# A change to a kernel

A Trainium2 kernel in Tile. Each change is traced through the code before it is run; then its result is given, and at the end why.

## The inputs

From the reference program:

~~~python
D_MODEL = 1024
BATCH = 1
SEQ = 2048
DEPTH = 1
DEC_BATCH = 8
DEC_SEQ = 4
PAST_LEN = 16384
PAGE_SIZE = 128
D_MIX = D_MODEL
W_A = D_MIX // 2
W_B = D_MIX - W_A
H_A = 8
HD_A = W_A // H_A
CONV_W = 4
LRU_C = 8.0
S5_GROUP = 16
G_B = W_B // S5_GROUP
N_S5 = 64
D_FF = 4 * D_MODEL
ALPHA = (2.0 * DEPTH) ** 0.25
BETA = (8.0 * DEPTH) ** -0.25
LN_EPS = 1e-5
kernel_name = "hymba_rglru_s5_deepnorm_adaln_step"
~~~

The reference program's inputs, by name, type and shape:

~~~text
x_prompt: float32 [1, 2048, 1024]
x_sample: float32 [8, 4, 1024]
state_conv: float32 [1, 8, 3, 512]
state_rglru_h: float32 [1, 8, 512]
state_s5_re: float32 [1, 8, 32, 64]
state_s5_im: float32 [1, 8, 32, 64]
c_prompt: float32 [1, 1024]
c_sample: float32 [8, 1024]
ada_w: float32 [1, 1024, 6144]
ada_b: float32 [1, 6144]
in_proj: float32 [1, 1024, 1536]
conv_w: float32 [1, 4, 512]
conv_b: float32 [1, 512]
rg_wr: float32 [1, 8, 64, 64]
rg_br: float32 [1, 8, 64]
rg_wi: float32 [1, 8, 64, 64]
rg_bi: float32 [1, 8, 64]
rg_lam: float32 [1, 512]
s5_a_re: float32 [1, 32, 64]
s5_a_im: float32 [1, 32, 64]
s5_log_dt: float32 [1, 32]
s5_b_re: float32 [1, 32, 64, 16]
s5_b_im: float32 [1, 32, 64, 16]
s5_c_re: float32 [1, 32, 16, 64]
s5_c_im: float32 [1, 32, 16, 64]
s5_d: float32 [1, 32, 16]
glu_w: float32 [1, 512, 512]
glu_b: float32 [1, 512]
out_proj: float32 [1, 1024, 1024]
ln1_g: float32 [1, 1024]
ln1_b: float32 [1, 1024]
mlp_w1: float32 [1, 1024, 4096]
mlp_b1: float32 [1, 4096]
mlp_w2: float32 [1, 4096, 1024]
mlp_b2: float32 [1, 1024]
ln2_g: float32 [1, 1024]
ln2_b: float32 [1, 1024]
~~~

## The kernel

This version passes the check below. Parts that the changes do not touch are left out, as marked.

~~~python
import math
from contextlib import ExitStack
import concourse.bass as bass
import concourse.tile as tile
from concourse import mybir
from concourse.masks import make_identity
from concourse._compat import with_exitstack
F32 = mybir.dt.float32
F32R = mybir.dt.float32r
I32 = mybir.dt.int32
AF = mybir.ActivationFunctionType
ALU = mybir.AluOpType
PSUM = bass.MemoryType.PSUM
DRAM = bass.MemoryType.DRAM
P = 128
D = 1024
KD = D // P
TP = 2048
NS, JS = 8, 4
TS = NS * JS
T = TP + TS
FF = 4096
G, NST, KC = 32, 64, 16
L = 8
NCH = TP // L
NC2 = NCH + 2 * NS
ALPHA = 2.0 ** 0.25
EPS = 1e-5
MAGIC = 12582912.0
@with_exitstack
def trunk(ctx: ExitStack, tc: tile.TileContext, *args):
# ... lines 32 to 35 left out
    V, S, Q, PE, SP = nc.vector, nc.scalar, nc.gpsimd, nc.tensor, nc.sync
    def tt(eng, out, in0, in1, op):
        return eng.tensor_tensor(out=out, in0=in0, in1=in1, op=op)
    def mul(eng, out, x, y):
        return tt(eng, out, x, y, ALU.mult)
    def add(eng, out, x, y):
        return tt(eng, out, x, y, ALU.add)
    def sub(eng, out, x, y):
        return tt(eng, out, x, y, ALU.subtract)
    def ts(eng, out, in0, s1, s2=None, op0=ALU.mult, op1=ALU.add):
        if s2 is None:
            eng.tensor_scalar(out, in0, s1, None, op0)
        else:
            eng.tensor_scalar(out, in0, s1, s2, op0, op1)
    def stt(out, in0, s, in1, op0=ALU.mult, op1=ALU.add):
        return V.scalar_tensor_tensor(out, in0, s, in1, op0, op1)
    def act(out, in_, f, **kw):
        return S.activation(out, in_, f, **kw).ins
    def f32(ap):
        return ap.bitcast(F32)
    def after_all(firsts, thens):
        for x in thens:
            for y in firsts:
                tc.add_manual_dep(x, y.name, mybir.DependencyInfo(mybir.DependencyClass.NoSync,
                                                                  mybir.DependencyReason.DATA), reason="table order")
    def split(hi, lo, src, eng):
        act(hi, src, AF.Copy)
        return sub(eng, lo, src, f32(hi))
    cst = ctx.enter_context(tc.tile_pool(name="cst", bufs=1))
    dr = ctx.enter_context(tc.tile_pool(name="dr", bufs=1, space=DRAM))
    def ctile(shape, nm, dt=F32):
        return cst.tile(shape, dt, tag=nm, name=nm)
    def dtile(shape, nm):
        return dr.tile(shape, F32, tag=nm, name=nm)
    Hd = dtile([KD, P, T], "Hd")
    Ud = dtile([4, L, P, NC2], "Ud")
    Yd = dtile([4, L, P, NC2], "Yd")
    Gd = dtile([4, P, T], "Gd")
    Xd = dtile([4, P, T], "Xd")
    Nd = dtile([KD, P, T], "Nd")
    Od = {g: dtile([4, 4, P, 704], f"Od{g}") for g in (1, 2)}
    Cd = dtile([2, 2, KD, P, 348], "Cd")
    BCd = dtile([4, P, 2, 8, P], "BCd")
    Td = dtile([240, 512], "Td")
    ident = ctile([P, P], "ident")
    make_identity(nc, ident)
    rowsA = [("ada_b", 48)]
    rowsB = [("mlp_b1", 32), ("conv_w", 16), ("conv_b", 4), ("rg_br", 4), ("rg_bi", 4), ("rg_lam", 4), ("glu_b", 4),
             ("mlp_b2", 8), ("ln1_g", 8), ("ln1_b", 8)]
    vec = {}
    mods = ctile([P, 48, 9], "mods")
    sc1p = ctile([P, KD, 9], "sc1p")
    cT = ctile([P, KD, 32], "cT")
    V.memset(cT, 0.0)
    sel = ctile([P, 2, 9], "sel")
    for n in range(2):
        add(V, sel[:, n, :], ident[:, 64 * n:64 * n + 9], ident[:, 64 * n + 32:64 * n + 41])
    ada_w = a["ada_w"][0]
    SH1, SC1, G1, SH2, SC2, G2 = [mods[:, 8 * i:8 * i + 8, :] for i in range(6)]
    xp = a["x_prompt"][0]
    xs = a["x_sample"].rearrange("s j d -> (s j) d")
    inw = a["in_proj"][0]
    xst = {}
    def rpool(name, bufs=1):
        return tc.tile_pool(name=name, bufs=bufs, side="right", reuse_waits="tile")
    def lpool(name, bufs=1):
        return tc.tile_pool(name=name, bufs=bufs, reuse_waits="tile")
    def bank(name, bufs=1):
        return tc.tile_pool(name=name, bufs=bufs, space=PSUM, reuse_waits="tile")
    psum = ctx.enter_context(bank("ps"))
    def ptile(shape, tag, nm):
        return psum.tile(shape, F32, tag=tag, name=nm, bufs=2)
    rp = ctx.enter_context(lpool("rp"))
    def raw_tile(nm):
        return rp.tile([P, D], F32, tag="raw", name=nm, bufs=3)
# ... lines 111 to 115 left out
    def wslot(nm, which, pool, bufs=5):
        return pool.tile([P, D], F32R, tag="w" + which, name=which + nm, bufs=bufs)
    def wpair(nm, src, eng, pool, view=None, scale=None, after_ins=None, hi_on_v=False):
        raw = stage[0]("r" + nm)
        with tc.issue_after(after_ins) if after_ins is not None else ExitStack():
            last_pair[0] = SP.dma_start(raw if view is None else view(raw), src).ins
        wh, wl = wslot(nm, "h", pool), wslot(nm, "l", pool)
        if scale is None:
            if hi_on_v:
                V.tensor_copy(wh, raw)
                sub(eng, wl, raw, f32(wh))
            else:
                split(wh, wl, raw, eng)
        else:
            ts(V, wh, raw, scale)
            stt(wl, raw, scale, f32(wh), ALU.mult, ALU.subtract)
        return wh, wl
    def by_k(t):
        return t.rearrange("p (k c) -> p k c", k=KD)
    def ada_load(sec, k, t):
        last_pair[0] = SP.dma_start(t, ada_w[k * P:(k + 1) * P, sec * D:(sec + 1) * D]).ins
        return t
    def ada_mm(pa, k, ws):
        for e, w in enumerate(ws):
            for n in range(2):
                q = 64 * n + 32 * e
                PE.matmul(pa[q:q + 32, :], cT[:, k + e, :], w[:, n * 512:n * 512 + 512], start=(k == 0),
                          stop=(k == KD - 2), tile_position=(0, q))
    def ada_fin(pa, sec):
        sb = raw_tile(f"adasb{sec}")[:, 0:512]
        V.tensor_copy(sb, pa)
        pm = ptile([P, 4, 2, 9], "C", f"pm{sec}")
        for k in range(4):
            PE.matmul(pm[:, k, :], sb[:, k * P:k * P + P], sel, start=True, stop=True)
        add(V, mods[:, sec * 8:sec * 8 + 8, :].rearrange("p (n k) s -> p k n s", n=2), pm,
            vec["ada_b"][:, sec * 8:sec * 8 + 8].rearrange("p (n k) -> p k n", n=2).unsqueeze(3).to_broadcast([P, 4, 2, 9]))
    def load_w(m, eng, pool, after_ins=None):
        wh, wl = wpair(f"win{m}", inw[:, m * P:m * P + P].rearrange("(k p) c -> p k c", p=P), eng, pool, by_k,
                       after_ins=after_ins)
        return by_k(wh), by_k(wl)
    RAW_GATE = (6, 7)
    GLU_BANKS, OUT_BANKS = "AB", "DB"
    def small(nm, n=4):
        return ctile([P, n], nm)
# ... lines 160 to 166 left out
    def rg_consts():
        z = small("z")
        ez = small("ez")
        s0 = small("s0")
        s1 = small("s1")
        lam = vec["rg_lam"]
        ts(V, z, lam, -1.0, None, ALU.mult)
# ... lines 174 to 177 left out
        mul(V, s0, s0, ez)
        mul(V, s1, s0, s0)
        acc = small("spacc")
        ts(V, acc, s1, 2.0 / 19.0, 2.0 / 17.0)
        for d in (15, 13, 11, 9, 7, 5, 3, 1):
            mul(V, acc, acc, s1)
            ts(V, acc, acc, 2.0 / d, None, ALU.add)
        mul(V, acc, acc, s0)
# ... lines 186 to 189 left out
    def rg_tile(rg, nm, tag, dt=F32, bufs=1, w=288):
        return rg.tile([P, 4, w], dt, tag=tag, name=nm, bufs=bufs)
    def rg_weights(rg):
        wgh = rg.tile([P, 2, 4, P], F32R, tag="wgh", name="wgh")
        wgl = rg.tile([P, 2, 4, P], F32R, tag="wgl", name="wgl")
        wgr = rg.tile([P, 2, 4, P], F32, tag="xc", name="wgr", bufs=2)
        Q.memset(wgr, 0.0)
        for g, key in enumerate(("rg_wr", "rg_wi")):
# ... lines 198 to 201 left out
        sct = rg.tile([24, 512], F32, tag="rr", name="sct")
        SP.dma_start(sct, a["state_conv"][0].rearrange("s w f -> (s w) f"))
        sht = rg.tile([8, 512], F32, tag="gi", name="sht")
# ... lines 205 to 209 left out
        xas = rg.tile([P, 4, NS, 7], F32, tag="xas", name="xas")
        V.tensor_copy(xas[:, :, :, 0:3], pst[:, :, 0:24].rearrange("p f (s w) -> p f s w", w=3))
        h0s = rg.tile([P, 4, NS], F32, tag="h0s", name="h0s")
        V.tensor_copy(h0s, pst[:, :, 24:32])
        rgs.update(wgh=wgh, wgl=wgl, xas=xas, h0s=h0s, h=None)
    def rg_conv(rg, pi):
        last = pi == 7
# ... lines 217 to 243 left out
    def rg_gates(rg, pi):
# ... lines 245 to 259 left out
        if pi:
            after_all(rgs[pi - 1]["root"], sig)
        b.update(rr=rr, gi=gi, th=th, sig=sig)
    def rg_scan(rg, pi):
        b = rgs[pi]
# ... lines 265 to 280 left out
        if last:
            a0 = rr[:, :, npr:n].rearrange("p f (s j) -> p f s j", j=JS)[:, :, :, 0]
            b0 = gi[:, :, npr:n].rearrange("p f (s j) -> p f s j", j=JS)[:, :, :, 0]
            t8 = rg.tile([P, 4, NS], F32, tag="t8", name="t8")
# ... lines 285 to 290 left out
        hp = rg.tile([P, 4], F32, tag="hp", name=f"hp{pi}", bufs=2)
# ... lines 292 to 298 left out
        yh = pool.tile([P, 4, 288], F32R, tag="yah", name=f"yah{pi}")
        yl = pool.tile([P, 4, 288], F32R, tag="yal", name=f"yal{pi}")
        split(yh[:, :, :n], yl[:, :, :n], gt[:, :, :n], Q)
        b["ya"] = (yh, yl)
    with lpool("ab") as ab:
        def halves(nm):
            return [(ab.tile([P, 4, 288], F32R, tag="hh", name=f"{nm}h{q}", bufs=4),
                     ab.tile([P, 4, 288], F32R, tag="hl", name=f"{nm}l{q}", bufs=4)) for q in range(2)]
        def proj(w, hs, nt, nm):
            wh, wl = w
            acc = ptile([P, 288], "A", nm)
            for k in range(KD):
                hh, hl = hs[k // 4]
                kk = k % 4
                PE.matmul(acc[:, :nt], wh[:, k, :], hh[:, kk, :nt], start=(k == 0), stop=False)
                PE.matmul(acc[:, :nt], wh[:, k, :], hl[:, kk, :nt], start=False, stop=False)
                PE.matmul(acc[:, :nt], wl[:, k, :], hh[:, kk, :nt], start=False, stop=(k == KD - 1))
            return acc
        def piece(hb):
            return hb * 256, 256 + (TS if hb == 7 else 0)
        u_out = {}
        WX = V, Q, Q, Q
        XB, WB = 4, 4
        def load_x(hb):
            xst[hb] = []
            for i in range(2):
                x = f32(wslot(f"x{hb}_{i}", "lh"[i], wpb))
                with tc.issue_after(u_out[hb - XB] if hb > 4 else last_pair[0]):
                    last_pair[0] = SP.dma_start(x, xp[hb * 256 + i * P:hb * 256 + i * P + P, :]).ins
                xst[hb].append(x)
        def make_h(hb):
            t0, nt = piece(hb)
            hfs = [ab.tile([P, 4, 288], F32, tag="hf", name=f"hf{hb}_{q}", bufs=2) for q in range(2)]
# ... lines 332 to 375 left out
        BARE = 2
        free = iter(["hh", "hl"] * 4)
        def early_tile(nm):
            return ab.tile([P, 4, 288], F32, tag=next(free), name=nm, bufs=4).rearrange("p f t -> p (f t)")[:, 0:D]
# ... lines 380 to 390 left out
        for nm, rows in (("A", rowsA), ("B", rowsB)):
            n = sum(r for _, r in rows)
            rt = ab.tile([P, 4, 288], F32, tag="hf", name="rt" + nm, bufs=2)[:, 0, 0:P]
# ... lines 394 to 399 left out
        def ada_early(sec, tile_):
            pa = ptile([P, 512], "D", f"pa{sec}")
            for k in range(0, KD, 2):
                ada_mm(pa, k, [ada_load(sec, k + e, tile_(f"ada{sec}_{k + e}")) for e in range(2)])
                for _ in range(2):
                    if vjobs:
                        S.dma_start(*vjobs.pop(0))
            return pa
        def vec_fin(nm):
            rt, rows, n = vec.pop(nm)
            ps = ptile([P, P], "C", "vps" + nm)
            PE.transpose(ps[:, :n], rt[:n, :], ident[:n, :n])
            vt = ctile([P, n], "vec" + nm)
            V.tensor_copy(vt, ps[:, :n])
            o = 0
            for key, r in rows:
                vec[key] = vt[:, o:o + r]
                o += r
# ... lines 418 to 435 left out
        def put_u(hb, m, xb, shift=None):
            ncc = 32 + (16 if hb == 7 else 0)
            if shift is not None:
                ts(V, xb[:, :, 0:32], xb[:, :, 0:32], shift, None, ALU.add)
            u_out[hb] = SP.dma_start(Ud[m, :, :, hb * 32:hb * 32 + ncc].rearrange("j p c -> p j c"), xb[:, :, :ncc]).ins
        for hb in range(8):
# ... lines 442 to 449 left out
            for m in range(4):
# ... lines 451 to 456 left out
                else:
                    xb = ab.tile([P, L, 48], F32, tag="stg", name=f"xb{hb}_{m}", bufs=4)
# ... lines 459 to 463 left out
                if hb >= BARE:
                    put_u(hb, m, xb)
            if not hb:
                ada_fin(pa0, 0)
                rg_consts()
        pair, s5_fin = s5r
        def load_h(hb):
            t0, nt = piece(hb)
            hs = halves(f"b{hb}")
            for q in range(2):
                hh, hl = hs[q]
                hf = ab.tile([P, 4, 288], F32, tag="hf", name=f"hg{hb}_{q}", bufs=2)
# ... lines 476 to 491 left out
        RG_AT = 5
        PAIR_U = [2.0 * i for i in range(16)] + [99]
        for hb in range(8):
# ... lines 495 to 503 left out
                gate_ps[0] = lambda nm: ptile([P, 512], "B", nm)
# ... lines 505 to 511 left out
            for m in range(8):
# ... lines 513 to 517 left out
                st = ab.tile([P, 384], F32, tag="stg", name=f"st{hb}_{m}", bufs=4)
# ... lines 519 to 525 left out
                        pa = ptile([P, 512], "D", f"pa{sec}")
# ... lines 527 to 532 left out
    AG = ctile([P, KD], "AG")
    AB = ctile([P, KD, 9], "AB")
# ... lines 535 to 545 left out
    def rstd_of(pool, mv, nm, np_):
        r = pool.tile([P, 1], F32, tag="rstd", name=nm, bufs=2)[:np_]
        v = pool.tile([P, 1], F32, tag="rvar", name=nm + "v", bufs=2)[:np_]
        t = pool.tile([P, 1], F32, tag="rtmp", name=nm + "t", bufs=2)[:np_]
        ts(V, v, mv[:, 1:2], EPS, None, ALU.add)
        V.tensor_scalar(t.bitcast(I32), v.bitcast(I32), 1, None, ALU.arith_shift_right)
        V.tensor_scalar(r.bitcast(I32), t.bitcast(I32), -1.0, 1597463007.0, ALU.mult, ALU.add)
        ts(V, v, v, -0.5, None, ALU.mult)
        for _ in range(3):
            stt(t, r, v, r, ALU.mult, ALU.mult)
            stt(r, t, 1.5, r, ALU.add, ALU.mult)
        return r
    HW = 348
    p5 = []
    last_w = [None]
    groups = [(0, 696, 348), (696, 692, 346), (1388, 660, 346)]
    NCK = FF // P // 2
    h2 = {}
    def h2_tile(pool, nm, gidx, n):
        h2[nm] = [pool.tile([P, 4, n * HW], F32R, tag=f"h2{nm}{x}", name=f"h2{nm}{x}{gidx}") for x in "hl"]
    def affine(x, ks, gidx, on_v=False):
# ... lines 567 to 578 left out
    def sums(ra, rb, w):
        a1, a2, b1, b2 = ra[..., :w], ra[..., w:], rb[..., :w], rb[..., w:]
        sub(V, a1, a2, a1)
        sub(V, a2, b2, a2)
        sub(V, b2, b2, a1)
        sub(V, b1, b1, b2)
    def h2_put(nm, kk, o, x, eng):
        n = x.shape[-1]
        ks = kk if isinstance(kk, int) else slice(*kk)
        split(h2[nm][0][:, ks, o:o + n], h2[nm][1][:, ks, o:o + n], x, eng)
    def first_rows(kk, hs, tile_):
        g0, npr, w = groups[0]
        rr = []
        for h in hs:
            r = tile_(f"nf{kk}_{h}_{len(hs)}")[:, :2 * w]
            last_w[0] = SP.dma_start(r, Nd[4 * h + kk, :, g0:g0 + 2 * w]).ins
            affine(r.unsqueeze(1), (4 * h + kk,), 0, len(hs) == 1)
            rr.append(r)
        return rr
    def first_h(tile_):
        w = groups[0][2]
        for nm, n in (("b1", 1), ("t13", 2), ("t42", 2)):
            h2_tile(p5r, nm, 0, n)
        for kk in range(4):
            ra, rb = first_rows(kk, (0, 1), tile_)
            h2_put("b1", kk, 0, ra[:, :w], Q)
            sums(ra, rb, w)
            h2_put("t13", kk, 0, ra, Q)
            h2_put("t42", kk, 0, rb, V)
    def first_b2(tile_):
        h2_tile(p5[0], "b2", 0, 2)
        for kk in range(4):
            rb, = first_rows(kk, (1,), tile_)
            h2_put("b2", kk, 0, rb, V if kk % 2 else Q)
# ... lines 613 to 623 left out
        SP.dma_start(Bd[0, kk, :, :w], rr[0][:, :w])
        SP.dma_start(Bd[1, kk, :, :n], rr[1])
        sums(rr[0], rr[1], w)
        SP.dma_start(Bd[2, kk, :, :n], rr[0])
        SP.dma_start(Bd[3, kk, :, :n], rr[1])
    def conv_h(gidx, tile_):
        w = groups[gidx][2]
        for i, nm in enumerate(("b1", "b2", "t13", "t42")):
            h2_tile(p5[0] if nm == "b2" else p5r, nm, gidx, 2 if i else 1)
        e = 0
        for nm, i, o in (("b1", 0, 0), ("b2", 1, 0), ("b2", 1, w), ("t42", 3, 0), ("t13", 2, 0), ("t42", 3, w),
                         ("t13", 2, w)):
            for kk in (0, 2):
                x = tile_(f"h{nm}{gidx}_{o}_{kk}")[:, :2 * w].rearrange("p (k t) -> p k t", k=2)
                with tc.issue_after(last_w[0]):
                    SP.dma_start(x, Od[gidx][i, kk:kk + 2, :, o:o + w].rearrange("k p t -> p k t"))
                h2_put(nm, (kk, kk + 2), o, x, CE[gidx - 1][e])
            e += 1
            yield
    CE = (Q, V, Q, Q, Q, V, V), (Q, V, Q, Q, Q, V, V)
    w1, w2 = a["mlp_w1"][0], a["mlp_w2"][0]
    turn4 = {"s": 0, "r": 0}
    SLOTS, RAWS = ["hhhhhs"], ["ltltltltl"]
    def quad(kind, nm):
        pat = (SLOTS if kind == "s" else RAWS)[0]
        x = pat[turn4[kind] % len(pat)]
        turn4[kind] += 1
        t = p5[0].tile([P, D], F32R, tag="slot" + x, name=nm, bufs=1 if x == "s" else 4) if x in "st" else wslot(nm, x, wpa)
        return t if kind == "s" else f32(t)
    def w_load(t, src):
        with ExitStack() as es:
            if last_w[0] is not None:
                es.enter_context(tc.issue_after(last_w[0]))
            last_w[0] = SP.dma_start(t, src).ins
    def operand(nm, v):
        t = quad("s", nm)
        hi, lo = (t[:, 512 * i:512 * i + 512].rearrange("p (a b) -> p a b", a=v.shape[1]) for i in range(2))
        split(hi, lo, v, Q)
        return hi, lo
    def order_of(gidx, c):
        if c:
            return "a11", "a12", "s2", "s1", "s3", "s4", "a22"
        return ("a11", "a12", "s4", "s2", "s1", "s3", "a22") if gidx else ("a11", "s2", "s1", "s3", "a22", "a12", "s4")
    def weights(gidx, c):
        nm = f"{gidx}_{c}"
        r = []
        for h in range(2):
            t = stage[0](f"rw1{h}_{nm}").rearrange("p (k c) -> p k c", k=4)
            w_load(t, w1[512 * h:512 * h + 512, c * 256:c * 256 + 256].rearrange("(k p) c -> p k c", p=P))
            r.append(t)
        a11, a21 = r[0][:, :, 0:P], r[0][:, :, P:2 * P]
        a12, a22 = r[1][:, :, 0:P], r[1][:, :, P:2 * P]
        at = {"a11": a11, "a12": a12, "a22": a22, "s1": a21, "s2": a11, "s3": a21, "s4": a12}
        ops, led = {}, False
        for key in order_of(gidx, c):
            if key[0] == "s" and not led:
                led = True
                add(V, a21, a21, a22)
                sub(V, a11, a21, a11)
            if key == "s3":
                sub(V, a21, a22, a11)
            elif key == "s4":
                sub(V, a12, a12, a11)
            ops[key] = operand(f"w1{key}_{nm}", at[key])
        return ops
    def weights2(gidx, c):
        r = []
        for f in range(2):
            t = stage[0](f"rw2{f}_{gidx}_{c}")
            w_load(t, w2[(2 * c + f) * P:(2 * c + f) * P + P, :])
            r.append(t)
        return [[operand(f"w2{f}{s_}_{gidx}_{c}", r[f][:, 512 * s_:512 * s_ + 512].unsqueeze(1)) for f in range(2)]
                for s_ in range(2)]
    p4_cm = lpool("p4")
    p4 = p4_cm.__enter__()
    turns = {}
    def rot(tags, nm):
        turns[tags] = turns.get(tags, -1) + 1
        return ptile([P, 512], tags[turns[tags] % len(tags)], nm)
    gate_ps[0] = lambda nm: rot(GLU_BANKS, nm)
    ya_pool[0] = p4
    rg_scan(rg, 1)
    def glu_in(pi):
        last = pi == 7
        npr = 256
        n = npr + (TS if last else 0)
        c0, ncp = pi * 32, 32
        ncc = ncp + (16 if last else 0)
        if pi:
            gy = p4.tile([P, 4, 288], F32, tag="gy", name=f"gy{pi}")
        else:
            gy = raw_tile("gy0").rearrange("p (f t) -> p f t", f=4)
        for f in range(4):
            SP.dma_start(gy[:, f, :npr].rearrange("p (i c) -> p i c", i=L),
                         Yd[f, :, :, c0:c0 + ncp].rearrange("i p c -> p i c"))
        if last:
            Q.tensor_copy(gy[:, :, npr:n], ysm)
        if pi:
            gyh = p4.tile([P, 4, 288], F32R, tag="gyh", name=f"gyh{pi}")
            gyl = p4.tile([P, 4, 288], F32R, tag="gyl", name=f"gyl{pi}")
# ... lines 724 to 729 left out
    for k in range(2):
        wh, wl = wpair(f"glu{k}", a["glu_w"][0][2 * k * P:2 * k * P + 2 * P, :].rearrange("(k p) c -> p k c", p=P), V, wpa,
                       lambda t: t.rearrange("p (k c) -> p k c", k=2))
        gw.append((wh.rearrange("p (k c) -> p k c", k=2), wl.rearrange("p (k c) -> p k c", k=2)))
    hgb = p4.tile([P, 4], F32, tag="hgb", name="hgb")
    ts(V, hgb, vec["glu_b"], 0.5, None, ALU.mult)
# ... lines 736 to 753 left out
    ysm = p4.tile([P, 4, TS], F32, tag="ysm", name="ysm")
# ... lines 755 to 758 left out
    def glu_block(pi):
# ... lines 760 to 763 left out
        yh = p4.tile([P, 4, 288], F32R, tag="ybh", name=f"ybh{pi}", bufs=2)
        yl = p4.tile([P, 4, 288], F32R, tag="ybl", name=f"ybl{pi}", bufs=2)
        glu_t = []
        for m in range(4):
            ms = slice(m * P, m * P + P)
            ac = gate_ps[0](f"glu{pi}_{m}")
            for k in range(4):
                wh, wl = gw[k // 2]
                kk = k % 2
                PE.matmul(ac[:, :n], wh[:, kk, ms], gyh[:, k, :n], start=(k == 0), stop=False)
                PE.matmul(ac[:, :n], wh[:, kk, ms], gyl[:, k, :n], start=False, stop=False)
                PE.matmul(ac[:, :n], wl[:, kk, ms], gyh[:, k, :n], start=False, stop=(k == 3))
            glu_t.append(act(ac[:, :n], ac[:, :n], AF.Tanh, scale=0.5, bias=hgb[:, m:m + 1]))
            stt(gy[:, m, :n], ac[:, :n], 1.0, gy[:, m, :n], ALU.add, ALU.mult)
# ... lines 778 to 791 left out
    def out_block(pi, ya, yb):
        t0 = pi * 256
        tiles = ([(256, TS, True)] if pi == 7 else []) + [(0, P, False), (P, P, False)]
        for ti, (o, w, smp) in enumerate(tiles):
# ... lines 796 to 798 left out
            if smp:
# ... lines 800 to 808 left out
                os_ = p4.tile([P, D], F32, tag="res", name="os")
            for half in range(2):
# ... lines 811 to 818 left out
                for k in range(0 if smp else KD):
                    yh, yl = ya if k < 4 else yb
                    wh, wl = wo[k]
                    kk = k % 4
                    PE.matmul(ac[:w, :], yh[:, kk, o:o + w], wh[:, hs], start=(k == 0), stop=False)
                    PE.matmul(ac[:w, :], yl[:, kk, o:o + w], wh[:, hs], start=False, stop=False)
                    PE.matmul(ac[:w, :], yh[:, kk, o:o + w], wl[:, hs], start=False, stop=(k == KD - 1))
                mul(V, ac[:w, :], ac[:w, :], gr[:w, hs])
                stt(xt[:w, hs], xt[:w, hs], ALPHA, ac[:w, :])
            work = lambda *x, at=(pi, ti, xt, w, smp, t0 + o): norm(*at, *x)
            if pi == 7 and ti in DEFER:
                deferred.append(work)
            else:
                work(p4)
    DEFER = (1, 2)
    deferred = []
    def norm(pi, ti, xt, w, smp, t, pool):
        st = pool.tile([P, 2, 6], F32, tag="st5", name=f"st_{pi}_{ti}", bufs=2)
        mv = pool.tile([P, 2], F32, tag="mv5", name=f"mv_{pi}_{ti}", bufs=2)
# ... lines 838 to 846 left out
        else:
            nT = pool.tile([P, D], F32, tag="res", name=f"nT{pi}_{ti}").rearrange("p (k t) -> p k t", k=KD)
# ... lines 849 to 855 left out
    def state_out():
        for nm, src, n in (("h", hout, 36), ("c", cout, 108)):
            pst = ptile([P, P], "C", "pst" + nm)[:n]
            PE.transpose(pst, src.rearrange("p f i -> p (f i)"), ident)
            ho = p4.tile([P, P], F32, tag="o" + nm, name="o" + nm)[:n]
# ... lines 861 to 871 left out
    g1r = p4.tile([P, D], F32, tag="g1r", name="g1r")
    g1_rows(g1r, 0, P)
    rg_conv(rg, 2)
    for pi in range(8):
# ... lines 876 to 879 left out
        if pi == 7:
# ... lines 881 to 883 left out
            def spare(tags, bufs, n):
                it = iter(tags * 3)
                return lambda nm: p4.tile([P, n], F32, tag=next(it), name=nm, bufs=bufs)
            stage[0] = spare(("ybh", "ybl"), 2, D)
            SLOTS[0] = "hl"
            wts = weights(0, 0)
            turn4["s"] = 4
            SLOTS[0] = "hhhhhs"
            stage[0] = spare(("gy", "gyh", "gyl"), 1, 2 * HW)
            first_h(stage[0])
# ... lines 894 to 904 left out
    with lpool("p5") as p5_:
        p5.append(p5_)
        acc = p5_.tile([P, 4, 4, HW], F32, tag="acc", name="acc")
        PRODUCTS = (("a11", "b11", True, (0,)), ("s1", "t1", False, (2, 3)), ("a12", "b21", False, (0,)),
                    ("s2", "t2", True, (2,)), ("s4", "b22", False, (2,)), ("s3", "t3", True, (3,)),
                    ("a22", "t4", True, (1,)))
        def block(q):
            return acc[:, 2 * q:2 * q + 2].rearrange("p a j t -> p (a j) t")
        def mlp1(gidx, c, wts=None):
            g0, npr, w = groups[gidx]
            ops = wts or weights(gidx, c)
            nm = f"{gidx}_{c}"
            hid = [p5_.tile([P, 2, HW], F32, tag="hid", name=f"hid{q}_{nm}", bufs=8) for q in range(2)]
            hid = [t[:, :, :w] for t in hid]
            def prod(key, rt, o, on=None):
                ps = rot(M1_BANKS, f"m1{key}_{nm}")[:, :w] if on is None else on
                wh, wl = ops[key]
                hh, hl = h2[rt]
                for k in range(4):
                    for i, (x, h) in enumerate(((wh, hh), (wh, hl), (wl, hh))):
                        PE.matmul(ps, x[:, k, :], h[:, k, o:o + w], start=(on is None and k + i == 0),
                                  stop=(k == 3 and i == 2), skip_group_check=on is not None)
                return ps
            def vt(v):
                return p5r.tile([P, HW], F32, tag="v", name=f"{v}_{nm}", bufs=3)[:, :w]
            def bias(f):
                return vec["mlp_b1"][:, 2 * c + f:2 * c + f + 1]
            def square(v, on_act=False):
                if on_act:
                    act(v, v, AF.Relu)
                    act(v, v, AF.Square)
                else:
                    stt(v, v, 0.0, v, ALU.max, ALU.mult)
            def put(f, q, ps, s):
                v = hid[q][:, f, :]
                stt(v, ps, bias(f), s, ALU.add, ALU.add)
                square(v, SQA[2 * f + q])
            s1, u2, u4 = vt("s1"), vt("u2"), vt("u4")
            v01, v10 = hid[1][:, 0, :], hid[0][:, 1, :]
            x = p5_s = None
            for key in order_of(gidx, c):
                if key == "a11":
                    x = prod(key, "b1", 0)
                    act(s1, x, AF.Copy)
                elif key == "a12":
                    put(0, 0, prod(key, "b2", 0), s1)
                elif key == "s2":
                    prod(key, "t42", w, x)
                    act(u2, x, AF.Copy)
                elif key == "s1":
                    p5_s = prod(key, "t13", 0)
                    add(V, u4, p5_s, u2)
                    if gidx and not c:
                        add(V, v01, v01, u4)
                        square(v01, SQA[1])
                elif key == "s3":
                    prod(key, "t13", w, x)
                    act(u2, x, AF.Copy)
                    put(1, 1, p5_s, u2)
                elif key == "s4":
                    ps = prod(key, "b2", w)
                    if gidx and not c:
                        act(v01, ps, AF.Identity, bias=bias(0))
                    else:
                        put(0, 1, ps, u4)
                else:
                    prod(key, "t42", 0, x)
                    act(v10, x, AF.Relu, bias=bias(1))
                    act(v10, v10, AF.Square)
            return hid
        lows = {}
        def behind(key, nm):
            return tc.issue_after(lows[nm]) if key in BEH else ExitStack()
        def part(nm, v):
            hh = p5_.tile([P, 2, HW], F32R, tag="hidh", name="h" + nm, bufs=PB)[:, :, :v.shape[2]]
            hl = p5_.tile([P, 2, HW], F32R, tag="hidl", name="l" + nm, bufs=PB)[:, :, :v.shape[2]]
            lows[nm.split('_', 1)[1]] = split(hh, hl, v, V).ins
            return hh, hl
        def mlp2_seven(gidx, c0, hids, steps=None):
            g0, npr, w = groups[gidx]
            pairs = []
            for i in range(0, len(hids), 2):
                av = {}
                for key, c, h in (("a11", 0, 0), ("a21", 0, 1), ("a22", 1, 1), ("a12", 1, 0)):
                    t = stage[0](f"q{key}_{gidx}_{c0 + i}").rearrange("p (f d) -> p f d", f=2)
                    r0 = 2 * (c0 + i + c) * P
                    w_load(t, w2[r0:r0 + 2 * P, 512 * h:512 * h + 512].rearrange("(f p) d -> p f d", p=P))
                    av[key] = t
                pairs.append((f"{gidx}_{c0 + i}", av, {"b11": hids[i][0], "b12": hids[i][1], "b21": hids[i + 1][0],
                                                       "b22": hids[i + 1][1]}))
            def lead(av, key, dst, x, y, op=sub):
                op(V, av[dst], av[x], av[y])
                av[key] = av[dst]
            def tail(bv, key, dst, x, y):
                sub(V, bv[dst], bv[x], bv[y])
                bv[key] = bv[dst]
            def prepare(l, nm, av, bv):
                if l == "s1":
                    with behind("s1", nm):
                        lead(av, "s1", "a21", "a21", "a22", add)
                    with behind("t1", nm):
                        tail(bv, "t1", "b12", "b12", "b11")
                elif l == "s2":
                    with behind("s2", nm):
                        lead(av, "s2", "a11", "s1", "a11")
                    with behind("t2", nm):
                        tail(bv, "t2", "t1", "b22", "t1")
                elif l == "s4":
                    with behind("s4", nm):
                        lead(av, "s4", "a12", "a12", "s2")
                elif l == "s3":
                    with behind("s3", nm):
                        lead(av, "s3", "s1", "a22", "s2")
                    with behind("t3", nm):
                        tail(bv, "t3", "b11", "t2", "b11")
                elif l == "a22":
                    with behind("t4", nm):
                        tail(bv, "t4", "b21", "b21", "t2")
            taken = [c0 > 0] * 4
            banks = None
            for l, r, grows, to in PRODUCTS:
                rs = []
                for nm, av, bv in pairs:
                    prepare(l, nm, av, bv)
                    rs.append(part(f"{r}_{nm}", bv[r]))
                fresh = not (grows and banks)
                if not grows:
                    ps = [rot(M2_BANKS, f"m2{l}_{gidx}_{c0}_{b}")[:, :w] for b in range(4)]
                else:
                    if fresh:
                        banks = [ptile([P, 512], X_BANKS[b], f"m2x_{gidx}_{c0}_{b}")[:, :w] for b in range(4)]
                    ps = banks
                for s_ in range(2):
                    for n, ((nm, av, bv), (hh, hl)) in enumerate(zip(pairs, rs)):
                        wh, wl = operand(f"w2{l}{s_}_{nm}", av[l][:, :, 256 * s_:256 * s_ + 256])
                        for jj in range(2):
                            js = slice(jj * P, jj * P + P)
                            for f in range(2):
                                for e, (x, h) in enumerate(((wh, hh), (wh, hl), (wl, hh))):
                                    PE.matmul(ps[2 * s_ + jj], x[:, f, js], h[:, f, :], start=(fresh and n + f + e == 0),
                                              stop=(n == len(pairs) - 1 and f + e == 3), skip_group_check=not fresh)
                    for b in (2 * s_, 2 * s_ + 1):
                        for q in to:
                            dst = acc[:, q, b, :w]
                            if taken[q]:
                                add(V, dst, ps[b], dst)
                            else:
                                act(dst, ps[b], AF.Copy)
                for q in to:
                    taken[q] = True
                if steps:
                    next(steps, None)
        def finish(gidx, av, r, k, t, n):
            np_ = max(0, min(n, groups[gidx][1] - t))
            if np_:
                act(av[:, :np_], av[:, :np_], AF.Identity, scale=G2[:, k, 0:1], bias=AB[:, k, 0:1])
            if np_ < n:
                sv = av[:, np_:n].rearrange("p (s j) -> p s j", j=JS)
                mul(V, sv, sv, G2[:, k, 1:9].unsqueeze(2).to_broadcast([P, NS, JS]))
                add(V, sv, sv, AB[:, k, 1:9].unsqueeze(2).to_broadcast([P, NS, JS]))
            stt(av, r, AG[:, k:k + 1], av)
        def mlp2_plain(gidx, sts, t0, n, ahead=None):
            g0, npr, w = groups[gidx]
            ops = [(wh, hh[:, f, t0:t0 + n], hl[:, f, t0:t0 + n]) for wh, (hh, hl) in sts for f in range(2)]
            for dt_ in (0, 4, 1, 5, 2, 6, 3, 7):
                ds_ = slice(dt_ % 4 * P, dt_ % 4 * P + P)
                if ahead:
                    ahead.pop(0)()
                ps = rot("AB" if t0 else "ABCD", f"m2_{gidx}_{t0}_{dt_}")
                for i, (wh, hh, hl) in enumerate(ops):
                    xh, xl = wh[dt_ // 4][i % 2]
                    PE.matmul(ps[:, :n], xh[:, 0, ds_], hh, start=(i == 0), stop=False)
                    PE.matmul(ps[:, :n], xh[:, 0, ds_], hl, start=False, stop=False)
                    PE.matmul(ps[:, :n], xl[:, 0, ds_], hh, start=False, stop=(i == len(ops) - 1))
                for q in range(2):
                    lo, hi = max(t0, q * w), min(t0 + n, q * w + w)
                    mid = min(hi, npr)
                    if lo < hi:
                        av = block(q)[:, dt_, lo - q * w:mid - q * w]
                        if dt_ in ON_ACT[t0 > 0] and mid - lo > P:
                            ft = p5r.tile([P, HW], F32, tag="v", name=f"ft_{t0}_{dt_}", bufs=3)[:, :mid - lo]
                            act(ft, ps[:, lo - t0:mid - t0], AF.Copy, scale=G2[:, dt_, 0:1])
                            add(Q, av, av, ft)
                        else:
                            stt(av, ps[:, lo - t0:mid - t0], G2[:, dt_, 0:1], av)
                    if mid < hi:
                        t32 = p5_.tile([P, NS, JS], F32, tag="t32", name=f"t32_{dt_}", bufs=2)
                        mul(V, t32, ps[:, mid - t0:hi - t0].rearrange("p (s j) -> p s j", j=JS),
                            G2[:, dt_, 1:9].unsqueeze(2).to_broadcast([P, NS, JS]))
                        av = block(q)[:, dt_, mid - q * w:hi - q * w].rearrange("p (s j) -> p s j", j=JS)
                        add(V, av, av, t32)
        def spill(gidx):
            w = groups[gidx][2]
            for i in (0, 2, 3, 1):
                k = 4 * (i % 2)
                SP.dma_start(Cd[gidx, i // 2, k:k + 4, :, :w].rearrange("k p t -> p k t"), acc[:, i, :, :w])
        def ln2(gidx, q, o, w, gb, last=False, ends=((0, 0), (0, 0)), banks="CC"):
            g0, npr, hw = groups[gidx]
            t = q * hw + o
            if gidx == 2:
                y = quad("r", f"y5_{gidx}{q}_{o}")
                src = block(q)[:, :, o:o + w]
            else:
                y = raw_tile(f"y5_{gidx}{q}_{o}")
                src = y.rearrange("p (k t) -> p k t", k=KD)[:, :, :w]
                res = p5_.tile([P, D], F32, tag="res", name=f"n5_{gidx}{q}_{o}").rearrange("p (k t) -> p k t", k=KD)[:, :, :w]
# ... lines 1111 to 1115 left out
            with tc.high_priority():
                st = p5_.tile([P, 2, 6], F32, tag="st5", name=f"st5_{gidx}{q}_{o}", bufs=2)
# ... lines 1118 to 1125 left out
                mv = p5_.tile([P, 2], F32, tag="mv5", name=f"mv5_{gidx}{q}_{o}", bufs=2)
                V.bn_aggr(mv[:w], st[:w])
                rs = p5_.tile([P, 1], F32, tag="rs5", name=f"rs5_{gidx}{q}_{o}", bufs=2)[:w]
# ... lines 1129 to 1134 left out
                hv = p5_.tile([P, 2], F32, tag="hv5", name=f"hv5_{gidx}{q}_{o}", bufs=2)[:w]
# ... lines 1136 to 1138 left out
                if not last:
                    nm = p5_.tile([P, 1], F32, tag="nm5", name=f"nm5_{gidx}{q}_{o}", bufs=2)[:w]
# ... lines 1141 to 1157 left out
        def ln2_rows(gidx):
            gb = []
            for key in ("ln2_g", "ln2_b"):
                t = raw_tile(f"{key}{gidx}")
                src = a[key]
                SP.dma_start(t, bass.AP(tensor=src.tensor, offset=src.offset, ap=[[0, P], [1, D]]))
                gb.append(t)
            return gb
        BEH = ("s4", "t3", "t4")
        SQA = (0, 1, 1, 1)
        PB = 3
        M1_BANKS, M2_BANKS, X_BANKS = "ADB", "CD", "ABAB"
        LATE = range(2, 14, 2)
        STAGE = range(4, 12)
        epst = sel[:, 0, 0:1]
        V.memset(epst, EPS)
        stage[0] = lambda nm: quad("r", nm)
        nxt = weights(0, 1)
        parts_ = iter("hlhl")
        first_b2(lambda nm: f32(p5_.tile([P, 2, HW], F32R, tag="hid" + next(parts_), name=nm, bufs=PB)).rearrange("p f t -> p (f t)"))
        late = []
        DEFC = 0
        for gidx in range(3):
            c0 = 0
            while c0 < NCK - 2 * (gidx == 2):
                hids = []
                for c in range(c0, min(c0 + 4, NCK - 2 * (gidx == 2))):
                    hids.append(mlp1(gidx, c, wts))
                    wts, nxt = nxt, None
# ... lines 1187 to 1189 left out
                    if late and c in LATE:
                        q, o = late.pop(0)
                        if gb is None:
                            gb = ln2_rows(gidx - 1)
                        ln2(gidx - 1, q, o, min(P, groups[gidx - 1][2] - o), gb)
                    if not gidx and c in STAGE:
                        i = STAGE.index(c)
                        stage_h(1 + i // 4, i % 4, raw_tile)
                steps = None
                if gidx < 2 and c == NCK - 1:
                    steps = conv_h(gidx + 1, raw_tile)
                mlp2_seven(gidx, c0, hids, steps)
                if steps:
                    wts = weights(gidx + 1, 0)
                    for _ in steps:
                        pass
                    spill(gidx)
                c0 += len(hids)
            late = [(q, o) for q in range(2) for o in range(0, groups[gidx][2], P)]
            gb = None
        hids = [mlp1(2, c) for c in (NCK - 2, NCK - 1)]
        g0, npr, w = groups[2]
        sts = []
        for i, tag in enumerate(("b1", "t42")):
            h2_tile(p5r, tag, 3, 1 if i == 0 else 2)
            hh, hl = (t.rearrange("p k t -> p (k t)")[:, :4 * w].rearrange("p (f t) -> p f t", f=2) for t in h2[tag])
            for q in range(2):
                split(hh[:, :, q * w:q * w + w], hl[:, :, q * w:q * w + w], hids[i][q], V)
            sts.append((weights2(2, NCK - 2 + i), (hh, hl)))
            SLOTS[0] = "slll"
            turn4["s"] = 0
        def fin_row(k):
            r = raw_tile(f"na{k}")[:, :2 * w]
            SP.dma_start(r, Nd[k, :, g0:g0 + 2 * w])
            for q in range(2):
                finish(2, block(q)[:, k, :w], r[:, q * w:q * w + w], k, q * w, w)
        rows = [lambda k=k: fin_row(k) for k in (0, 4, 1, 5, 2, 6, 3, 7)]
        PARTS = ((0, 436, ((0, 116), (116, 115), (231, 115), (346, 90))), (436, 256, ((564, 128), (436, 128))))
        ON_ACT = (), (0, 4)
        VV, VQ, QQ = (1, 1), (1, 0), (0, 0)
        ENDS = (VQ, VQ), (QQ, QQ), (VQ, VQ), (QQ, QQ), (VQ, VV), None
        LT_BANKS = "CC", "DD", "CC", "DD", "AB", "CC"
        for e, (t0, n, tiles) in enumerate(PARTS):
            mlp2_plain(2, sts, t0, n, rows if e == 0 else None)
            if e == 0:
                gb = ln2_rows(2)
            for i, (o, m) in enumerate(tiles):
                q = o // w
                ln2(2, q, o - q * w, m, gb, e == len(PARTS) - 1 and i == len(tiles) - 1, ENDS[4 * e + i],
                    LT_BANKS[4 * e + i])
def expf(V, ts, stt, tt, small, out, x, n):
    kf = small("ex_k", n)
    r = small("ex_r", n)
    p = small("ex_p", n)
# ... lines 1244 to 1257 left out
def s5(ctx, nc, tc, a, outs, rpool, ps, ident, scratch, o):
    V, S, Q, PE, SP = nc.vector, nc.scalar, nc.gpsimd, nc.tensor, nc.sync
# ... lines 1260 to 1263 left out
    W = 48
    last = o["last"]
    def load(out, in_):
        with tc.issue_after(last[0]):
            SP.dma_start(out, in_)
    PB = slice(32, 48)
    GB = slice(0, 32)
    top, bot = slice(0, 64), slice(64, 128)
    def tp(shape, nm):
        return ps(shape, "C", nm)
    def yp(shape, nm):
        return ps(shape, "B", nm)
    sc = ctx.enter_context(rpool("s5c"))
    def keep(shape, nm):
        return sc.tile(shape, F32, tag=nm, name=nm)
    rho = keep([P, 16], "rho")
    A4r = keep([P, 32], "A4r")
    A4i = keep([P, 32], "A4i")
    H0 = keep([P, 8, 32], "H0")
    H0w = keep([P, 8, 32], "H0w")
    VS = keep([P, 8, 32], "VS")
    FIN = keep([P, 2, 16], "FIN")
    Es = keep([P, 16, 2, 16], "Es")
    def turn(eng, E, f0, f1, w):
        src = E[:, :, :, 0:w]
        sh = list(src.shape)
        mul(eng, f0, src, E[:, :, 0:1, w - 1:w].to_broadcast(sh))
        mul(eng, f1, src, E[:, :, 1:2, w - 1:w].to_broadcast(sh))
        sub(eng, E[:, :, 0, w:2 * w], f0[:, :, 0], f1[:, :, 1])
        add(eng, E[:, :, 1, w:2 * w], f0[:, :, 1], f1[:, :, 0])
    with rpool("s5b") as pool:
        def one(shape, nm, dt=F32):
            return pool.tile(shape, dt, tag=nm, name=nm)
        def slot(shape, nm, i):
            return pool.tile(shape, F32, tag=f"slot{i}", name=nm)
        def small(nm, n=W):
            return one([P, n], "s5" + nm)
        rw = slot([W, 3, P], "rw", 0)
        for i, key in enumerate(("s5_a_re", "s5_a_im")):
# ... lines 1303 to 1341 left out
        PR = one([P, 9, W], "PR")
        PI = one([P, 9, W], "PI")
# ... lines 1344 to 1349 left out
        for w in (1, 2, 4):
            br = PR[:, w:w + 1, :].to_broadcast([P, w, W])
            bi = PI[:, w:w + 1, :].to_broadcast([P, w, W])
            lo, hi = slice(1, 1 + w), slice(1 + w, 1 + 2 * w)
            mul(V, t0[:, :w], PR[:, lo], br)
            mul(V, t1[:, :w], PI[:, lo], bi)
            sub(V, PR[:, hi], t0[:, :w], t1[:, :w])
            mul(V, t0[:, :w], PR[:, lo], bi)
            mul(V, t1[:, :w], PI[:, lo], br)
            add(V, PI[:, hi], t0[:, :w], t1[:, :w])
        mul(V, rho, mag[:, PB], mag[:, PB])
        mul(V, rho, rho, rho)
# ... lines 1362 to 1385 left out
        for dst, key in ((Br, "s5_b_re"), (Bi, "s5_b_im")):
# ... lines 1387 to 1404 left out
        for dst, s0, half, sg, src in ((Q1, 7, top, 1, PR), (Q1, 7, bot, 1, PI), (Q2, 7, top, -1, PI),
                                       (Q2, 7, bot, 1, PR), (R1, 1, top, 1, PR), (R1, 1, bot, -1, PI),
                                       (R2, 1, top, -1, PI), (R2, 1, bot, -1, PR)):
# ... lines 1408 to 1410 left out
        CT = []
        for i, key in enumerate(("s5_c_re", "s5_c_im")):
# ... lines 1413 to 1435 left out
        for i, key in enumerate(("state_s5_re", "state_s5_im")):
# ... lines 1437 to 1440 left out
        for src, dst in ((sr, H0), (sw, H0w)):
# ... lines 1442 to 1448 left out
        for b in range(4):
            gs = slice(8 * b, 8 * b + 8)
            Bx = slot(shp, f"Bx{b}", 0)
            CA = slot(shp, f"CA{b}", 1)
            tm = slot(shp, f"tm{b}", 2)
            def pb(q):
                return q[:, gs, :].unsqueeze(3).to_broadcast(shp)
            def kb(q):
                return q.unsqueeze(2).to_broadcast(shp)
# ... lines 1458 to 1497 left out
    def pt_(shape, nm, tag, dt=F32, bufs=1):
        return pool.tile(shape, dt, tag=tag, name=nm, bufs=bufs)
    def pair(p, spare):
        b, q = divmod(p, 4)
        g0 = 2 * q
        U = pt_([P, 2, NC2], f"U{p}", "U", bufs=2)
# ... lines 1504 to 1506 left out
        M = pt_([P, 2, 2, P], f"M{p}", "M", bufs=2)
# ... lines 1508 to 1510 left out
        SP.dma_start(Tf, bass.AP(tensor=td.tensor, offset=td.offset, ap=[[512, P], [16 * 512, 8], [1, 32]]))
        E = pt_([P, 2, NCH], f"E{p}", "E", bufs=2)
# ... lines 1513 to 1594 left out
        for i, dst in enumerate((o_srs, o_sis)):
            SP.dma_start(dst[0].rearrange("(h s) g n -> (s g) h n", h=2), so[:, :, i, :])
    yield pair, fin
_INS = ["x_prompt", "x_sample", "state_conv", "state_rglru_h", "state_s5_re", "state_s5_im", "c_prompt", "c_sample",
# ... lines 1599 to 1601 left out
_OUTS = [((1, 2048, 1024), "float32"), ((8, 4, 1024), "float32"), ((1, 1, 3, 512), "float32"),
# ... lines 1603 to 1605 left out
def kernel(**inputs):
# ... lines 1607 to 1613 left out
    for name in _INS:
        v = _np.ascontiguousarray(inputs[name])
        arrays[f"in_{name}_dram"] = v
        args.append(nc.dram_tensor(f"in_{name}_dram", v.shape, _mybir.dt.from_np(v.dtype), kind="ExternalInput").ap())
    for i, (shape, dtype) in enumerate(_OUTS):
        dt = _mybir.dt.from_np(_np.dtype(dtype))
        args.append(nc.dram_tensor(f"out_{i}_dram", shape, dt, kind="ExternalOutput").ap())
# ... lines 1621 to 1625 left out
~~~

## The check

Each version is built for the chip and then run in the instruction-level simulator with its race detector on. The run must end, and the outputs must be finite and agree with the reference within bounds. A version can fail by a data race, a semaphore race, a deadlock, NaN or inf, wrong values, a read of memory that it has not written, or a refusal by the build. The simulator fills memory that was never written with NaN and refuses most reads of bytes that still belong to an earlier tile. Tile gives a tile its slot at its first write; tiles of one tag take their slots in the order in which the code first writes them, while other ready work may be reordered; a deadlock over slots is found when the kernel is built. The race detector takes semaphore waits and drains, with what follows from them, as order. Queue order serves between TensorE's matmuls and transposes, except in the row-tile case below; on another engine it does not order a compute instruction's write after an earlier compute instruction's read, whatever the distance. It also counts as data races, when nothing orders them, two engines on one PSUM bank and 32-partition quadrant, reads included; two matmuls from different row tiles of one tiling mode into one bank and quadrant; and two Pool instructions in which different Q7 cores both read or both write the same 16 partitions, the cores being counted from each operand's start partition. A wait on an engine's compute instruction covers its earlier compute instructions. Most reads of SBUF or PSUM bytes last written under another tensor's name are refused, padding included.

## Change 1, to the kernel above

~~~diff
--- before.py
+++ after.py
@@ -77,6 +77,8 @@
     Cd = dtile([2, 2, KD, P, 348], "Cd")
     BCd = dtile([4, P, 2, 8, P], "BCd")
     Td = dtile([240, 512], "Td")
+    W1d = dr.tile([16, 7, P, D], F32, tag="W1d", name="W1d")
+    W2d = dr.tile([8, 7, 2, P, D], F32, tag="W2d", name="W2d")
     ident = ctile([P, P], "ident")
     make_identity(nc, ident)
     rowsA = [("ada_b", 48)]
@@ -643,29 +645,41 @@
     CE = (Q, V, Q, Q, Q, V, V), (Q, V, Q, Q, Q, V, V)
     w1, w2 = a["mlp_w1"][0], a["mlp_w2"][0]
     turn4 = {"s": 0, "r": 0}
-    SLOTS, RAWS = ["hhhhhs"], ["ltltltltl"]
+    SLOTS, RAWS, READY = ["hhhhhs"], ["ltltltltl"], "hlthlthlthlthls"
+    turn4["c"] = 0
+    KEYS = ("a11", "a12", "a22", "s1", "s2", "s3", "s4")
     def quad(kind, nm):
-        pat = (SLOTS if kind == "s" else RAWS)[0]
+        pat = READY if kind == "c" else (SLOTS if kind == "s" else RAWS)[0]
         x = pat[turn4[kind] % len(pat)]
         turn4[kind] += 1
         t = p5[0].tile([P, D], F32R, tag="slot" + x, name=nm, bufs=1 if x == "s" else 4) if x in "st" else wslot(nm, x, wpa)
-        return t if kind == "s" else f32(t)
+        return f32(t) if kind == "r" else t
     def w_load(t, src):
         with ExitStack() as es:
             if last_w[0] is not None:
                 es.enter_context(tc.issue_after(last_w[0]))
             last_w[0] = SP.dma_start(t, src).ins
-    def operand(nm, v):
+    def both(t, n):
+        return [t[:, 512 * i:512 * i + 512].rearrange("p (a b) -> p a b", a=n) for i in range(2)]
+    def operand(nm, v, keep=None):
         t = quad("s", nm)
-        hi, lo = (t[:, 512 * i:512 * i + 512].rearrange("p (a b) -> p a b", a=v.shape[1]) for i in range(2))
+        hi, lo = both(t, v.shape[1])
         split(hi, lo, v, Q)
+        if keep is not None:
+            SP.dma_start(keep, f32(t))
         return hi, lo
+    def kept(nm, src, n):
+        t = quad("c", nm)
+        w_load(f32(t), src)
+        return both(t, n)
     def order_of(gidx, c):
         if c:
             return "a11", "a12", "s2", "s1", "s3", "s4", "a22"
         return ("a11", "a12", "s4", "s2", "s1", "s3", "a22") if gidx else ("a11", "s2", "s1", "s3", "a22", "a12", "s4")
     def weights(gidx, c):
         nm = f"{gidx}_{c}"
+        if gidx:
+            return {key: kept(f"w1{key}_{nm}", W1d[c, KEYS.index(key)], 4) for key in order_of(gidx, c)}
         r = []
         for h in range(2):
             t = stage[0](f"rw1{h}_{nm}").rearrange("p (k c) -> p k c", k=4)
@@ -684,7 +698,7 @@
                 sub(V, a21, a22, a11)
             elif key == "s4":
                 sub(V, a12, a12, a11)
-            ops[key] = operand(f"w1{key}_{nm}", at[key])
+            ops[key] = operand(f"w1{key}_{nm}", at[key], W1d[c, KEYS.index(key)])
         return ops
     def weights2(gidx, c):
         r = []
@@ -985,7 +999,7 @@
             pairs = []
             for i in range(0, len(hids), 2):
                 av = {}
-                for key, c, h in (("a11", 0, 0), ("a21", 0, 1), ("a22", 1, 1), ("a12", 1, 0)):
+                for key, c, h in () if gidx else (("a11", 0, 0), ("a21", 0, 1), ("a22", 1, 1), ("a12", 1, 0)):
                     t = stage[0](f"q{key}_{gidx}_{c0 + i}").rearrange("p (f d) -> p f d", f=2)
                     r0 = 2 * (c0 + i + c) * P
                     w_load(t, w2[r0:r0 + 2 * P, 512 * h:512 * h + 512].rearrange("(f p) d -> p f d", p=P))
@@ -993,8 +1007,9 @@
                 pairs.append((f"{gidx}_{c0 + i}", av, {"b11": hids[i][0], "b12": hids[i][1], "b21": hids[i + 1][0],
                                                        "b22": hids[i + 1][1]}))
             def lead(av, key, dst, x, y, op=sub):
-                op(V, av[dst], av[x], av[y])
-                av[key] = av[dst]
+                if not gidx:
+                    op(V, av[dst], av[x], av[y])
+                    av[key] = av[dst]
             def tail(bv, key, dst, x, y):
                 sub(V, bv[dst], bv[x], bv[y])
                 bv[key] = bv[dst]
@@ -1036,7 +1051,11 @@
                     ps = banks
                 for s_ in range(2):
                     for n, ((nm, av, bv), (hh, hl)) in enumerate(zip(pairs, rs)):
-                        wh, wl = operand(f"w2{l}{s_}_{nm}", av[l][:, :, 256 * s_:256 * s_ + 256])
+                        at = W2d[c0 // 2 + n, KEYS.index(l), s_]
+                        if gidx:
+                            wh, wl = kept(f"w2{l}{s_}_{nm}", at, 2)
+                        else:
+                            wh, wl = operand(f"w2{l}{s_}_{nm}", av[l][:, :, 256 * s_:256 * s_ + 256], at)
                         for jj in range(2):
                             js = slice(jj * P, jj * P + P)
                             for f in range(2):
@@ -1210,6 +1229,8 @@
         hids = [mlp1(2, c) for c in (NCK - 2, NCK - 1)]
         g0, npr, w = groups[2]
         sts = []
+        SLOTS[0], RAWS[0] = "hhhh", "tttt"
+        turn4.update(s=0, r=0)
         for i, tag in enumerate(("b1", "t42")):
             h2_tile(p5r, tag, 3, 1 if i == 0 else 2)
             hh, hl = (t.rearrange("p k t -> p (k t)")[:, :4 * w].rearrange("p (f t) -> p f t", f=2) for t in h2[tag])
@@ -1218,6 +1239,8 @@
             sts.append((weights2(2, NCK - 2 + i), (hh, hl)))
             SLOTS[0] = "slll"
             turn4["s"] = 0
+        RAWS[0] = "ltltltltl"
+        turn4["r"] = 0
         def fin_row(k):
             r = raw_tile(f"na{k}")[:, :2 * w]
             SP.dma_start(r, Nd[k, :, g0:g0 + 2 * w])
~~~

### Trace

1. The diff, in order.
   - Two DRAM tiles in `dr`: `W1d` [16,7,128,1024] and `W2d` [8,7,2,128,1024], F32.
   - `READY`, counter `turn4["c"]`, `KEYS`. `quad` gets kind "c" and returns F32R for "s" and "c", F32 for "r".
   - `both` makes the two half views. `operand` may store its tile to DRAM (`keep`). `kept` loads such a tile back through `w_load`.
   - `weights`: for `gidx` > 0, seven `kept` loads; for 0, operands are stored to `W1d[c, i]`.
   - `mlp2_seven`: no `w2` loads and no `lead` arithmetic when `gidx` > 0; operands are stored or loaded at `W2d[c0 // 2 + n, i, s_]`.
   - Tail: `SLOTS`/`RAWS` become "hhhh"/"tttt" with counters zeroed, then `RAWS` returns to "ltltltltl" with r=0.

2. Shapes. In `weights`, `at[key]` is [128,4,128], so `both(t, 4)` gives hi = columns 0..511 and lo = 512..1023, viewed [128,4,128]. `kept(..., 4)` uses the same cut. In `mlp2_seven` the view is [128,2,256] and `kept(..., 2)` matches. `W1d[c, i]` and `W2d[x, i, s_]` are both [128,1024], as is the tile. `split` writes both halves, so the stored 1024 columns are all initialised.

3. Is every `W1d` row written before it is read? Group 0 runs `c` = 0..15. `weights(0, 0)` is built in the `pi == 7` part, `weights(0, 1)` as `nxt`, the others in `mlp1` (or in left-out lines 1187 to 1189). `order_of(0, 0)` and `order_of(0, c)` each list all seven names. Group 1 reads 0..15; group 2 reads 0..13, then 14 and 15 in the final `mlp1` calls. All are covered.

4. Same question for `W2d`. Group 0 has `c0` = 0, 4, 8, 12 with four hids, so two pairs: first indices 0,1 / 2,3 / 4,5 / 6,7. `PRODUCTS` names a11, s1, a12, s2, s4, s3, a22, all in `KEYS`, with `s_` 0 and 1. Group 2 at `c0` = 12 has hids for 12 and 13, one pair, index 6. Covered, and 7 is the largest index.

5. Do the stored values equal what later groups used to compute? For `c` = 0 in group 0 the order is a11, s2, s1, s3, a22, a12, s4. a11 is split before `sub(V, a11, a21, a11)`; a12 is split before s4 overwrites it; a22 is never overwritten. Group 1 fetches by key, so its different order is harmless. For w2, `lead` s1, s2, s4, s3 overwrite a21, a11, a12, s1 after a11 and a12 have been used. The store reads the operand tile, not these raw views, so later in-place arithmetic cannot alter it. Values agree.

6. With `gidx` > 0, `av` is `{}`. Does anything index it? `lead` tests `not gidx` before touching it, and `av[l]` sits in the `else` arm. `behind("s4", nm)` then encloses no instruction; `lows[nm]` exists from the earlier `part`. `tail` still runs on V for the hidden operands, which are per group and must be recomputed.

7. DRAM ordering. The store and the load are both issued on SP, and sharing a queue does not order them; the Trainium skill's DMA page says that a dependent DMA needs the first one's completion semaphore. Both sides are accesses of the same pool tile, `W1d` or `W2d`, so the read after write is tracked and waited on, as with `Nd` or `Cd`. The store also reads the operand slot, so slot release includes it: a later overwrite waits for the DMA as well as for the matmuls.

8. DMA legality. Is there a cast? The same page allows casting only from GpSimd and counts a float32r destination as a cast. The store uses `f32(t)` to F32 and the load uses `f32(t)` from F32: no cast, legal on SP. The bits were already rounded by the F32R outputs of `split`. The matmul then reads as F32R a tile filled by DMA under an F32 view. Whether the builder objects to such a producer is not decided by a printed line; the Trainium skill does not say. That remains a risk, not a finding.

9. Slots. `READY` = "hlthlthlthlthls" has 5 h, 5 l, 4 t, 1 s: exactly the bufs (5, 5, 4, 1). One `weights` call takes 7 of 15, two take 14. Loads come in `order_of` order and are consumed in that order, so a wait for the oldest tile is a wait on an earlier matmul. In `mlp2_seven` each tile is loaded just before its own six matmuls per `jj`, f pair, and 28 per call cycle through 15 slots with no later event needed to free one.

10. First handover. `mlp2_seven(0, 12)` ends with operands in h/s and raws in l/t. `weights(1, 0)` takes h,l,t,h,l,t,h. Their former holders are freed by splits, matmuls and stores of earlier code. `conv_h` places its loads after `last_w[0]`, an earlier load; its `h2_put` waits on finished `mlp1` products, its first raw tiles on `stage_h`'s sums and stores, and its later raw tiles on earlier splits. No edge goes forward, so no cycle. In group 1, `last_w[0]` is now a recent `kept` load, whose slot also depends only on earlier matmuls.

11. Stores on SP. Could a store waiting on Q block a load that the split needs? The store depends on its own operand; its raw data was loaded earlier in code, and the added orders all point backwards. It delays later loads without closing a loop.

12. Tail. The final two `mlp1` calls use `kept`. `weights2(2, 14)` takes raws t,t and operands h,h,h,h; then "slll" from 0 gives `weights2(2, 15)` raws t,t and operands s,l,l,l. The long-lived set is 4 h, 1 s, 3 l, within 5, 1, 5. In `ln2(2, ...)` the six y tiles go l,t,l,t,l,t. Two l slots are free for part 0; the third l belongs to part 1, after its matmuls, when either an old y or an operand is released. No slot waits on its own future.

13. Races on engines. No PSUM bank or tag changes. The removed V operations carried waits only for `av` tiles and for the raw tiles in `weights`, which no longer exist when `gidx` > 0. `split` still uses S and Q as before. SBUF pools keep their tags and sizes. DRAM grows by 2 × 112 × 512 KiB = 112 MiB, small beside 24 GiB.

14. Weighing. Every read has a writer under the same tile name, the values match by key and the slot patterns close. The riskiest new access is `w_load(f32(t), src)` feeding F32R matmuls from DRAM; its data order is closed by the tracked `W1d`/`W2d` tiles and its dtype by the `f32` view. What is left is a builder objection to that producer, or a slot deadlock through the left-out lines. The forecast is a pass.

Verdict before the run: it passes the check (chance of passing: 77 in 100).

### Result

The version passed the check. It also gave the right result on a Trainium2 chip.

## Why change 1 passed

A near version deadlocked:

~~~text
DeadlockException: Deadlock detected!
Tile w200_2_15_22099 (needed by I-22100, InstActivation from kernel.py::53) is waiting for a slot of tag 'slots' of pool 'p5' (bufs=1); all of that tag's slots are held by w200_2_14_22077.
Tile m2_2_436_0_22427 (needed by I-22428, InstMatmult from kernel.py::1095) is waiting for a slot of tag 'A' of pool 'ps' (bufs=2); all of that tag's slots are held by m2_2_0_0_22119, m2_2_0_2_22211.
Tile m2_2_436_6_22516 (needed by I-22517, InstMatmult from kernel.py::1095) is waiting for a slot of tag 'B' of pool 'ps' (bufs=2); all of that tag's slots are held by m2_2_436_4_22446, m2_2_436_5_22482.
[cut]
~~~

From that version to this one:

~~~diff
--- before.py
+++ after.py
@@ -1230,4 +1230,6 @@
         g0, npr, w = groups[2]
         sts = []
+        SLOTS[0], RAWS[0] = "hhhh", "tttt"
+        turn4.update(s=0, r=0)
         for i, tag in enumerate(("b1", "t42")):
             h2_tile(p5r, tag, 3, 1 if i == 0 else 2)
@@ -1238,4 +1240,6 @@
             SLOTS[0] = "slll"
             turn4["s"] = 0
+        RAWS[0] = "ltltltltl"
+        turn4["r"] = 0
         def fin_row(k):
             r = raw_tile(f"na{k}")[:, :2 * w]
~~~

The place most easily broken is the tail. `weights2(2, 14)` and `weights2(2, 15)` make eight operands, all kept in `sts` until `mlp2_plain` has run both entries of `PARTS`. The second call runs under "slll", so its first operand takes the only `slots` slot (bufs=1). The first call must therefore leave that slot alone.

The `s` counter used to arrive right by its count. It starts at 4, and the original kernel adds 217 operands in group 0 (15 × 7 + 4 × 28), 224 in group 1 and 210 in group 2: 655, which is 1 modulo 6, so `hhhhhs` gave h, h, h, h. With `kept` counting under "c", groups 1 and 2 no longer add. The counter stays at 221, which is 5 modulo 6: s.

That is the near version's message: `w200_2_15` waits for `slots`, held by `w200_2_14`. `SLOTS[0], RAWS[0] = "hhhh", "tttt"` with `turn4.update(s=0, r=0)` fixes the first four to h, leaving 4 h, 1 s, 3 l within 5, 1, 5.

The deciding rule, that a slot frees only after its tile's last use, comes from the code's bufs and the message.

The trace in hindsight. Step 12 decided it: it lists h,h,h,h, then s,l,l,l, against the bufs. It did not count where the `s` counter would stand without the reset (221, giving s), which is why the reset is needed.

Step 9 is false in "28 per call": group 2 at `c0` = 12 has one pair, so 14. Its "six matmuls per `jj`, f pair" is also wrong if read as one `jj` and one f: that has three, so six per `jj` and twelve per tile. Its conclusion stands.

Step 3 leaned partly on left-out lines for where later `weights` calls are built. The pass settles step 8's doubt about a DMA-filled F32R operand for the builder, and the right result on the chip covers this use there. It also settles step 14's doubt about a slot deadlock through left-out lines.

To carry over. When a change moves some allocations off a shared rotating tag counter, recount that counter modulo the pattern length at each later user, above all where long-lived tiles need a tag with one slot.
